# A change to a kernel

A Trainium2 kernel in Tile. Each change is traced through the code before it is run; then its result is given, and at the end why.

## The inputs

From the reference program:

~~~python
D_MODEL = 1024
BATCH = 1
SEQ = 512
DEPTH = 2
N_MIXERS = 4
EPS = 1e-6
D_FF = 2816
REL_BUCKETS = 32
REL_MAX_DIST = 2048
REL_HEADS = 8
A_HEADS = 8
A_HEAD_DIM = D_MODEL // A_HEADS
IDX_HEADS = 8
IDX_DIM = 64
TOPK_MAX = 256
Q_BLOCK = 128
A_SPLITS = (D_MODEL, 2 * D_MODEL, 3 * D_MODEL,
            3 * D_MODEL + IDX_HEADS * IDX_DIM,
            3 * D_MODEL + IDX_HEADS * IDX_DIM + IDX_DIM)
A_IN = 3 * D_MODEL + IDX_HEADS * IDX_DIM + IDX_DIM + IDX_HEADS
B_CHUNK = 128
B_HALF = 3 * D_MODEL
B_GROUPS = 8
C_KERNEL = 31
D_PAIRS = ((128, 1), (512, 4), (2048, 16))
D_NGROUPS = len(D_PAIRS)
D_HEADS = 8
D_HEAD_DIM = 64
D_BLOCK = 128
D_SPAN = D_BLOCK * max(dil for _, dil in D_PAIRS)
D_IN = 3 * D_NGROUPS * D_HEADS * D_HEAD_DIM
D_OUT = D_HEADS * D_HEAD_DIM
kernel_name = "hybrid_interleaved_dsa_gmlp_conv_dilated"
_drawn_inputs = setup_inputs
def setup_inputs(seed: int = 0) -> dict:
    key = jax.random.key(seed)
    ks = jax.random.split(key, 32)
    nrm = lambda k, shape, s: jax.random.normal(k, shape, jnp.float32) * s
    nA, nB, nC, nD = n_uses(0), n_uses(1), n_uses(2), n_uses(3)
    D = D_MODEL
    return {
        "x": nrm(ks[0], (BATCH, SEQ, D), 1.0),
        "norm_g": 1.0 + nrm(ks[1], (DEPTH, 3, D), 0.05),
        "final_g": 1.0 + nrm(ks[2], (D,), 0.05),
        "ffn_w_in": nrm(ks[3], (DEPTH, 2, D, 2 * D_FF), D ** -0.5),
        "ffn_w_out": nrm(ks[4], (DEPTH, 2, D_FF, D), D_FF ** -0.5),
        "rel_table": nrm(ks[5], (REL_BUCKETS, REL_HEADS), 0.5),
        "a_w_in": nrm(ks[6], (nA, D, A_IN), D ** -0.5),
        "a_w_out": nrm(ks[7], (nA, D, D), D ** -0.5),
        "b_w_in": nrm(ks[8], (nB, D, 2 * B_HALF), D ** -0.5),
        "b_b_in": nrm(ks[9], (nB, 2 * B_HALF), 0.02),
        "b_ln_g": 1.0 + nrm(ks[10], (nB, B_HALF), 0.05),
        "b_ln_b": nrm(ks[11], (nB, B_HALF), 0.02),
        "b_w_sp": nrm(ks[12], (nB, B_GROUPS, B_CHUNK, B_CHUNK), B_CHUNK ** -0.5),
        "b_b_sp": 1.0 + nrm(ks[13], (nB, B_GROUPS, B_CHUNK), 0.05),
        "b_w_out": nrm(ks[14], (nB, B_HALF, D), B_HALF ** -0.5),
        "c_w_pw1": nrm(ks[15], (nC, D, 2 * D), D ** -0.5),
        "c_b_pw1": nrm(ks[16], (nC, 2 * D), 0.02),
        "c_w_dw": nrm(ks[17], (nC, C_KERNEL, D), C_KERNEL ** -0.5),
        "c_b_dw": nrm(ks[18], (nC, D), 0.02),
        "c_ln_g": 1.0 + nrm(ks[19], (nC, D), 0.05),
        "c_ln_b": nrm(ks[20], (nC, D), 0.02),
        "c_w_pw2": nrm(ks[21], (nC, D, D), D ** -0.5),
        "c_b_pw2": nrm(ks[22], (nC, D), 0.02),
        "d_w_in": nrm(ks[23], (nD, D, D_IN), D ** -0.5),
        "d_w_out": nrm(ks[24], (nD, D_OUT, D), D_OUT ** -0.5),
    }
def setup_inputs(seed=0):
    import zlib
    import numpy as np
    out = dict(_drawn_inputs(seed))
    spreads = {}
    factors = {'b_b_in': 3.843, 'b_ln_g': 3.371, 'b_ln_b': 8.0, 'b_b_sp': 3.186}
    for name, (base, spread) in spreads.items():
        noise = np.random.default_rng([zlib.crc32(name.encode()), seed]).standard_normal(out[name].shape)
        drawn = base * np.exp(spread * noise) if base else spread * noise
        out[name] = __import__('jax').numpy.asarray(drawn.astype(out[name].dtype))
    for name, factor in factors.items():
        out[name] = (out[name] * factor).astype(out[name].dtype)
    return out
~~~

## The kernel

This version passes the check below. Parts that the changes do not touch are left out, as marked.

~~~python
import itertools
import math
from contextlib import ExitStack
import numpy as np
import concourse.bass as bass
import concourse.tile as tile
from concourse import mybir
from concourse.masks import make_identity
from concourse._compat import with_exitstack
F32 = mybir.dt.float32
F32R = mybir.dt.float32r
I32 = mybir.dt.int32
AF = mybir.ActivationFunctionType
ALU = mybir.AluOpType
PSUM = bass.MemoryType.PSUM
P = 128
D = 1024
S = 512
KD = D // P
NT = S // P
DFF = 2816
EPS = 1e-6
HEADS = 8
IDX_HEADS = 8
IDX_DIM = 64
TOPK = 128
BUCKETS = 32
MAX_DIST = 2048
BH = 3072
NBH = BH // P
GROUPS = 8
GT = NBH // GROUPS
MAGIC = float(0x5F3759DF)
# ... lines 34 to 94 stand in the diff
@with_exitstack
def tile_trunk(ctx: ExitStack, tc, specs_out, xT, wst, gT, rel, onehot, bu, bv, lng, lnb, wspT, bsp, out):
    nc = tc.nc
    const = ctx.enter_context(tc.tile_pool(name="const", bufs=1))
    wpool = ctx.enter_context(tc.tile_pool(name="wpool", bufs=1))
    small = ctx.enter_context(tc.tile_pool(name="small", bufs=1))
    psum = ctx.enter_context(tc.tile_pool(name="psum", bufs=1, space=PSUM))
    dram = ctx.enter_context(tc.tile_pool(name="dram", bufs=1, space=bass.MemoryType.DRAM))
    ctx.enter_context(tc.manual_schedule())
    counter = [0]
    def uname(s):
        counter[0] += 1
        return f"{s}_{counter[0]}"
    def pad(pool, size):
        pool.tile([P, size // 4], F32, name=uname("pad"))
    W = WeightStream(nc, wpool, wst)
    mm = nc.tensor.matmul
    def bank(tag="acc"):
        return psum.tile([P, 512], F32, tag=tag, bufs=4, name=uname(tag))
    H = [const.tile([P, S], F32, name=f"h{j}") for j in range(KD)]
    pad(const, 480)
    XH = [const.tile([P, S], F32R, name=f"xh{j}") for j in range(KD)]
    XL = [const.tile([P, S], F32R, name=f"xl{j}") for j in range(KD)]
    pad(const, 32)
# ... lines 119 to 125 stand in the diff
        nc.sync.dma_start(H[j], xT[j])
    ident = const.tile([P, P], F32, name="ident")
    make_identity(nc, ident)
    ones = const.tile([P, P], F32, name="ones")
    nc.vector.memset(ones, 1.0)
    ones_r = const.tile([P, P], F32R, name="ones_r")
    nc.scalar.activation(ones_r, ones, AF.Copy)
    def rsqrt(v, shape):
        i = small.tile(shape, I32, tag=f"s0_{shape[1]}", bufs=1, name=uname("nwi"))
        t = small.tile(shape, F32, tag=f"s1_{shape[1]}", bufs=1, name=uname("nwt"))
        y = small.tile(shape, F32, tag=f"nwy{shape[1]}", bufs=1, name=uname("nwy"))
        nc.vector.tensor_scalar(i, v.bitcast(I32), 1, None, op0=ALU.logical_shift_right)
        nc.vector.tensor_scalar(y.bitcast(I32), i, -1.0, MAGIC, op0=ALU.mult, op1=ALU.add)
        for _ in range(3):
            nc.vector.tensor_tensor(t, y, y, op=ALU.mult)
            nc.vector.scalar_tensor_tensor(t, t, -0.5, v, op0=ALU.mult, op1=ALU.mult)
            nc.vector.scalar_tensor_tensor(y, t, 1.5, y, op0=ALU.add, op1=ALU.mult)
        return y
    acc = [None]
    def weigh(j, norm):
        g = g_sb[:, norm, j:j + 1]
        nc.scalar.activation(XH[j], H[j], AF.Copy, scale=g)
        nc.vector.scalar_tensor_tensor(XL[j], H[j], g, XH[j].bitcast(F32), op0=ALU.mult, op1=ALU.subtract)
    def square(j, s=slice(0, S), adder=nc.vector):
        if j == 0:
            if s.start == 0:
                acc[0] = small.tile([P, S], F32, tag="acc", bufs=1, name=uname("sqacc"))
            nc.scalar.activation(acc[0][:, s], H[j][:, s], AF.Square)
        else:
            sq = small.tile([P, S], F32, tag="s0_512", bufs=1, name=uname("sq"))
            nc.scalar.activation(sq[:, s], H[j][:, s], AF.Square)
            adder.tensor_tensor(acc[0][:, s], acc[0][:, s], sq[:, s], op=ALU.add)
    def prepare(j, norm):
        weigh(j, norm)
        square(j)
    def token_scale(tag="aux"):
        ah = small.tile([P, S], F32R, tag="s0_512", bufs=1, name=uname("ah"))
        al = small.tile([P, S], F32R, tag="s1_512", bufs=1, name=uname("al"))
        nc.scalar.activation(ah, acc[0], AF.Copy)
        nc.vector.tensor_tensor(al, acc[0], ah.bitcast(F32), op=ALU.subtract)
        ps = bank(tag)
        mm(ps, ones_r, ah, start=True, stop=False)
        mm(ps, ones_r, al, start=False, stop=True)
        v = small.tile([P, S], F32, tag="ms", bufs=1, name=uname("ms"))
        nc.vector.tensor_scalar(v, ps, 1.0 / D, EPS, op0=ALU.mult, op1=ALU.add)
        return rsqrt(v, [P, S])
    def as_columns(rb):
        ps = bank("aux")
        for t in range(NT):
            nc.tensor.transpose(ps[:, t * P:(t + 1) * P], rb[:, t * P:(t + 1) * P], ident)
        c = small.tile([P, NT], F32, tag="rcol", bufs=1, name=uname("rcol"))
        nc.vector.tensor_copy(c, ps.rearrange("p (t q) -> p t q", q=P)[:, :, 0])
        return c
    def mul3(ps, w, x, first, last):
        (wh, wl), (xh, xl) = w, x
        mm(ps, wh, xh, start=first, stop=False)
        mm(ps, wh, xl, start=False, stop=False)
        mm(ps, wl, xh, start=False, stop=last)
    def x_parts(k):
        return XH[k], XL[k]
    def group(banks, cols, K, spec, parts=x_parts, hooks={}, stop=True):
        for k in range(K):
            for ps, c in zip(banks, cols):
                mul3(ps, W.take(spec(k, c)), parts(k), k == 0, stop and k == K - 1)
            if k in hooks:
                hooks[k]()
        if K in hooks:
            hooks[K]()
    def single(ps, c, K, spec, parts=x_parts):
        for k in range(K):
            mul3(ps, W.take(spec(k, c)), parts(k), k == 0, k == K - 1)
# ... lines 197 to 276 stand in the diff
        split(rel_sb, rh, rl)
        for s in (slice(0, TBW // 2), slice(TBW // 2, TBW)):
            ps = bank("aux")
            mm(ps[:HEADS, :TBW // 2], rh, oh[:, s], start=True, stop=False)
            mm(ps[:HEADS, :TBW // 2], rl, oh[:, s], start=False, stop=True)
            nc.vector.tensor_copy(rows[:, s], ps[:HEADS, :TBW // 2])
        d = dram.tile([HEADS, P, TBW], F32, name="dist")
        nc.gpsimd.dma_start(d, rows.unsqueeze(1).broadcast_to([HEADS, P, TBW]))
        return d
    def mixer_a(dist, next_norm):
        QI0 = 3 * D
        KI0 = QI0 + IDX_HEADS * IDX_DIM
        WI0 = KI0 + IDX_DIM
        def spec_a(k, c):
            if c == "kw":
                return ("a_w_in", (0,), k * P, [(0, KI0, IDX_DIM), (IDX_DIM, WI0, IDX_HEADS)])
            return ("a_w_in", (0,), k * P, [(0, c, P)])
        with ExitStack() as stack:
            ap = stack.enter_context(tc.tile_pool(name="mixa", bufs=1))
            V = [ap.tile([P, D], F32, name=f"v{t}") for t in range(NT)]
            score = {b: ap.tile([P, (b + 1) * P], F32, name=f"score{b}") for b in range(1, NT)}
            pad(ap, 352)
            rq = ap.tile([P, NT], F32, name="rq")
            caus = ap.tile([P, P], F32, name="caus")
            nc.gpsimd.memset(caus, 0.0)
            nc.gpsimd.affine_select(out=caus, in_=caus, compare_op=ALU.is_ge, fill=MASKED, base=0,
                                    pattern=[[-1, P]], channel_multiplier=1)
            mask = {0: caus}
            R = {}
            def scale():
                R["b"] = token_scale("acc")
            kw = bank()
            pq = [bank("aux") for _ in range(4)]
            group([kw] + pq, ["kw"] + [QI0 + P * i for i in range(4)], KD, spec_a, hooks={1: scale})
            rb = R["b"]
            QK = {}
            def projections(heads, tag):
                for h in heads:
                    for which in range(2):
                        ps = bank(tag)
                        for k in range(KD):
                            mul3(ps, W.take(spec_a(k, which * D + h * P)), x_parts(k), k == 0, k == KD - 1)
                            yield
                        t = ap.tile([P, S], F32, tag="qk", bufs=12, name=uname("qk"))
                        if which:
                            nc.vector.tensor_tensor(t, ps, rb, op=ALU.mult)
                        else:
                            nc.scalar.activation(t, ps, AF.Copy)
                        QK[h, which] = t
            def max8(b, m):
                m[0] = ap.tile([P, 8], F32, tag="m8", bufs=4, name=uname("m8"))
# ... lines 328 to 330 left out
            def to_mask(b):
                nc.vector.tensor_scalar(score[b], score[b], (TAKEN + NOT_CAUSAL) / 2, MASKED,
                                        op0=ALU.is_gt, op1=ALU.mult)
# ... lines 334 to 341 left out
            with tc.tile_pool(name="mixai", bufs=1) as ip:
# ... lines 343 to 347 left out
                lo, hi = slice(0, IDX_DIM), slice(IDX_DIM, P)
# ... lines 349 to 362 left out
                for i, _ in enumerate(projections(range(1), "acc")):
                    if i != KD:
                        continue
                    rc = R["c"] = as_columns(rb)
# ... lines 367 to 395 left out
                def v_half(c, tag):
                    banks = [bank(tag) for _ in range(NT)]
                    for k in range(KD):
                        wh, wl = W.take(*[spec_a(k, 2 * D + c * 512 + i * P) for i in range(4)])
                        for t in range(NT):
                            xh, xl = XH[k][:, t * P:(t + 1) * P], XL[k][:, t * P:(t + 1) * P]
# ... lines 402 to 406 left out
                    for t in range(NT):
                        nc.scalar.activation(V[t][:, c * 512:(c + 1) * 512], banks[t], AF.Copy,
                                             scale=R["c"][:, t:t + 1])
# ... lines 410 to 414 left out
            vp = stack.enter_context(tc.tile_pool(name="mixav", bufs=1))
            pad(vp, 352)
            O = {}
            first = []
# ... lines 419 to 458 left out
            def turn(h, b):
                n = (b + 1) * P
                pr, _ = prob.pop((h, b))
# ... lines 462 to 468 left out
            def values(h, b):
# ... lines 470 to 475 left out
                if b == NT - 1:
                    oh = vp.tile([P, S], F32R, name=f"oh{h}")
# ... lines 478 to 502 left out
            def finish(j, ps):
                nc.vector.tensor_tensor(H[j], ps, H[j], op=ALU.add)
                prepare(j, next_norm)
# ... lines 506 to 509 left out
            last = HEADS - 1
# ... lines 511 to 518 left out
    def mixer_b(next_norm):
        with tc.tile_pool(name="mixb", bufs=1) as bp:
            V = [bp.tile([P, BH], F32, name=f"bv{t}") for t in range(NT)]
            wT = bp.tile([P, GROUPS, P], F32, name="wT")
            wsum = bp.tile([P, GROUPS, P], F32, name="wsum")
# ... lines 524 to 531 left out
            R = {}
            with tc.tile_pool(name="mixbv", bufs=1) as vp:
# ... lines 534 to 543 left out
                for c in range(6):
                    tag = "aux" if c % 2 else "acc"
                    banks = [bank(tag) for _ in range(NT)]
                    for k in range(KD):
                        wh, wl = W.take(*[("b_w_in", (0,), k * P, [(0, BH + c * 512 + i * P, P)]) for i in range(4)])
                        for t in range(NT):
                            xh, xl = XH[k][:, t * P:(t + 1) * P], XL[k][:, t * P:(t + 1) * P]
# ... lines 551 to 571 left out
            rb = R["b"]
# ... lines 573 to 582 left out
            CH = 8
            with tc.tile_pool(name="mixbu", bufs=1) as up:
                Y = {}
                def u_part(d):
                    ps = bank("acc")
                    single(ps, d, KD, lambda k, c: ("b_w_in", (0,), k * P, [(0, c * P, P)]))
                    u = up.tile([P, S], F32, tag="u", bufs=3, name=uname("u"))
                    nc.vector.tensor_tensor(u, ps, rb, op=ALU.mult)
                    nc.scalar.activation(u, u, AF.Gelu_apprx_tanh, bias=bu_sb[:, d:d + 1])
                    return u
                def gated(d, u):
                    g = d // GT
                    W.background_until(lambda: normed[0] >= NT * (d // 4 + 1))
                    ps = bank("aux")
                    for t in range(NT):
                        mm(ps[:, t * P:(t + 1) * P], V[t][:, d * P:(d + 1) * P], wT[:, g, :], start=True, stop=True)
                    t1 = up.tile([P, P], F32, tag="t1", bufs=2, name=uname("t1"))
                    nc.vector.scalar_tensor_tensor(t1, wsum[:, g, :], lnb_sb[:, d:d + 1], bs[:, g, :],
                                                   op0=ALU.mult, op1=ALU.add)
                    y = up.tile([P, NT, P], F32, tag="y", bufs=1, name=uname("y"))
                    nc.vector.scalar_tensor_tensor(y, ps.rearrange("p (t q) -> p t q", q=P), lng_sb[:, d:d + 1],
                                                   t1.unsqueeze(1).broadcast_to([P, NT, P]),
                                                   op0=ALU.mult, op1=ALU.add)
                    yf = y.rearrange("p t q -> p (t q)")
                    nc.vector.tensor_tensor(yf, yf, u, op=ALU.mult)
                    yh = up.tile([P, S], F32R, tag="byh", bufs=CH + 1, name=uname("byh"))
                    yl = up.tile([P, S], F32R, tag="byl", bufs=CH + 1, name=uname("byl"))
                    split(yf, yh, yl)
                    Y[d] = (yh, yl)
                def out_part(ch):
                    d0 = ch * CH
                    last = d0 + CH == NBH
                    def spec(k, c):
                        return ("b_w_out", (0,), (d0 + k) * P, [(0, c * P, P)])
                    banks = {j: bank("acc") for j in range(4)} if last else {}
                    if last:
                        group(banks.values(), range(4), CH, spec, lambda k: Y[d0 + k])
                    for j in range(KD):
                        if j not in banks:
                            banks[j] = bank("aux" if last else "acc")
                            single(banks[j], j, CH, spec, lambda k: Y[d0 + k])
                        nc.vector.tensor_tensor(H[j], banks[j], H[j], op=ALU.add)
                        if last:
                            prepare(j, next_norm)
                u, lag = {}, 2
                for d in range(NBH + lag):
                    if d < NBH:
                        u[d] = u_part(d)
                    if d >= lag:
                        gated(d - lag, u.pop(d - lag))
                    if d > lag and (d - lag) % CH == 0:
                        out_part((d - lag) // CH - 1)
                out_part(NBH // CH - 1)
    def into(norm):
        return lambda j, s: prepare(j, norm)
    def behind(k):
        if k + 1 < KD:
            weigh(k + 1, 0)
# ... lines 641 to 701 stand in the diff
    m = np.arange(TBW)
    d = np.maximum(S - 1 - m, 0)
    half = BUCKETS // 2
    df = np.maximum(d, 1).astype(np.float32)
    large = half + (np.log(df / np.float32(half)) / np.float32(math.log(MAX_DIST / half))
                    * np.float32(BUCKETS - half)).astype(np.int32)
    b = np.where(d < half, d, np.minimum(large, BUCKETS - 1))
    return (np.arange(BUCKETS)[:, None] == b[None, :]).astype(np.float32)
def kernel(**inputs):
    import concourse.bacc as bacc
    from concourse.bass_utils import run_bass_kernel_spmd
    a = {k: np.asarray(v) for k, v in inputs.items()}
    c = np.ascontiguousarray
    gains = np.concatenate([a["norm_g"].reshape(6, D), a["final_g"].reshape(1, D)], axis=0)
    arrays = {
        "xT": c(a["x"][0].T.reshape(KD, P, S)),
        "wst": np.zeros((N_LOADS, P, LOAD * P), np.float32),
        "gT": c(gains.reshape(7, KD, P).transpose(2, 0, 1)),
        "rel": c(a["rel_table"]),
        "onehot": _buckets(),
        "bu": c(a["b_b_in"][0, :BH].reshape(NBH, P).T),
        "bv": c(a["b_b_in"][0, BH:]),
        "lng": c(a["b_ln_g"][0].reshape(NBH, P).T),
# ... lines 725 to 729 left out
    aps = [nc.dram_tensor(f"in_{n}", v.shape, mybir.dt.from_np(v.dtype), kind="ExternalInput").ap()
           for n, v in arrays.items()]
    out = nc.dram_tensor("out_0", (KD, P, S), F32, kind="ExternalOutput").ap()
    specs = []
    with tile.TileContext(nc) as tc:
        tile_trunk(tc, specs, *aps, out)
    wst = arrays["wst"].reshape(N_LOADS, P, LOAD, P)
    for i, (name, lead, r0, cols) in enumerate(specs):
        w = a[name][lead]
        for to, frm, n in cols:
            wst[i // LOAD, :, i % LOAD, to:to + n] = w[r0:r0 + P, frm:frm + n]
    r = run_bass_kernel_spmd(nc, [{f"in_{n}": v for n, v in arrays.items()}], core_ids=[0])
    got = r.results[0]["out_0"]
    return c(got.reshape(D, S).T).reshape(1, S, D)
~~~

## The check

Each version is built for the chip and then run in the instruction-level simulator with its race detector on. The run must end, and the outputs must be finite and agree with the reference within bounds. A version can fail by a data race, a semaphore race, a deadlock, NaN or inf, wrong values, a read of memory that it has not written, or a refusal by the build. The simulator fills memory that was never written with NaN and refuses most reads of bytes that still belong to an earlier tile. Tile gives a tile its slot at its first write; tiles of one tag take their slots in the order in which the code first writes them, while other ready work may be reordered; a deadlock over slots is found when the kernel is built.

## Change 1, to the kernel above

~~~diff
--- before.py
+++ after.py
@@ -34,61 +34,150 @@
 NOT_CAUSAL = -3.0e38
 TAKEN = -3.3e38
 MASKED = -3.0e38
-CONV = 4
 LOAD = 8
-N_PIECES = 4 * 528 + 296 + 576 + 88
-N_LOADS = N_PIECES // LOAD
+HALF = S // 2
+CHUNKS = (3, 4, 3)
+FFN_PLAN = "PPPP" + "SSS" + "P" * 8 + "SSSS" + "P" * 8 + "SSS" + "P" * 6
+PLAN = FFN_PLAN + "P" * 37 + FFN_PLAN + FFN_PLAN + "P" * 72 + FFN_PLAN + "P" * 6
+N_LOADS = sum(4 if k == "S" else 1 for k in PLAN)
+N_PIECES = N_LOADS * LOAD
 TBW = 640
 class WeightStream:
-    AHEAD = 5
-    LOADS_AHEAD = 3
+    RINGS = {"raw": 4, "r22": 1, "w": 3, "x": 2}
+    FORMS = 7
     def __init__(self, nc, pool, dram):
         self.nc, self.pool, self.dram = nc, pool, dram
+        self.spool = None
         self.specs = []
+        self.loads, self.units = [], []
+        for kind in PLAN:
+            base, n = len(self.units), len(self.loads)
+            if kind == "P":
+                self.loads.append(("raw", base))
+                self.units.append(("P", n, 0))
+            else:
+                self.loads += [("raw", base + 4), ("raw", base + 4), ("r22", base + 6), ("raw", base + 5)]
+                self.units += [("F", n, f) for f in range(self.FORMS)]
+        self.used = {r: [] for r in self.RINGS}
         self.raw, self.conv = {}, {}
+        self.sum = None
         self.loaded = self.converted = 0
+        self.current, self.at = -1, LOAD
+        self.half_done = False
         self.background = []
         self.pops = 1
         self.lo_engine = nc.vector
-    def load_first(self, between):
-        self._load_to(1, between)
+    def _free(self, ring, below):
+        used, n = self.used[ring], self.RINGS[ring]
+        return len(used) < n or used[-n] < below
     def _load_to(self, n, between=None):
         while self.loaded < min(n, N_LOADS):
             i = self.loaded
-            t = self.pool.tile([P, LOAD * P], F32, tag="raw", bufs=self.LOADS_AHEAD + 1, name=f"raw{i}")
+            ring, last = self.loads[i]
+            if not self._free(ring, self.converted) or (ring == "r22" and self.spool is None):
+                return
+            if ring == "r22":
+                t = self.spool.tile([P, LOAD * P], F32, tag="r22", bufs=1, name=f"raw{i}")
+            else:
+                t = self.pool.tile([P, LOAD * P], F32, tag="raw", bufs=4, name=f"raw{i}")
+            self.used[ring].append(last)
             if between is None:
                 self.nc.sync.dma_start(t, self.dram[i])
             else:
-                half = CONV * P
+                half = LOAD // 2 * P
                 self.nc.sync.dma_start(t[:, :half], self.dram[i, :, :half])
                 between()
                 self.nc.sync.dma_start(t[:, half:], self.dram[i, :, half:])
             self.raw[i] = t
             self.loaded += 1
+    def _parts(self, u, ring):
+        pool = self.pool if ring == "w" else self.spool
+        hi = pool.tile([P, LOAD * P], F32R, tag=ring + "hi", bufs=self.RINGS[ring], name=f"whi{u}")
+        lo = pool.tile([P, LOAD * P], F32R, tag=ring + "lo", bufs=self.RINGS[ring], name=f"wlo{u}")
+        self.used[ring].append(u)
+        self.conv[u] = (hi, lo)
+        return hi, lo
+    def _split(self, src, hi, lo, s=slice(0, LOAD * P)):
+        self.nc.scalar.activation(hi[:, s], src[:, s], AF.Copy)
+        self.lo_engine.tensor_tensor(lo[:, s], src[:, s], hi[:, s].bitcast(F32), op=ALU.subtract)
+    def start(self, between):
+        self._load_to(1, between)
+    def first_half(self):
+        hi, lo = self._parts(0, "w")
+        self._split(self.raw[0], hi, lo, slice(0, LOAD // 2 * P))
+        self.converted = 1
+    def _source(self, i, f):
+        r11, r21, r22, r12 = (self.raw.get(i + j) for j in range(4))
+        tt = self.nc.vector.tensor_tensor
+        if f == 0:
+            return r11
+        if f == 1:
+            self.sum = self.spool.tile([P, LOAD * P], F32, tag="wsum", bufs=1, name=f"wsum{i}")
+            tt(self.sum, r21, r22, op=ALU.add)
+            return self.sum
+        if f == 2:
+            tt(self.sum, self.sum, r11, op=ALU.subtract)
+            return self.sum
+        if f == 3:
+            return r12
+        if f == 4:
+            tt(r21, r11, r21, op=ALU.subtract)
+            return r21
+        if f == 5:
+            tt(r12, r12, self.sum, op=ALU.subtract)
+            return r12
+        return r22
     def _convert_to(self, n):
-        while self.converted < min(n, N_PIECES // CONV):
-            c = self.converted
-            i, part = divmod(c * CONV, LOAD)
-            self._load_to(i + self.LOADS_AHEAD + (part > 0))
-            src = self.raw[i][:, part * P:(part + CONV) * P]
-            hi = self.pool.tile([P, CONV * P], F32R, tag="whi", bufs=self.AHEAD + 1, name=f"whi{c}")
-            lo = self.pool.tile([P, CONV * P], F32R, tag="wlo", bufs=self.AHEAD + 1, name=f"wlo{c}")
-            self.nc.scalar.activation(hi, src, AF.Copy)
-            self.lo_engine.tensor_tensor(lo, src, hi.bitcast(F32), op=ALU.subtract)
-            self.conv[c] = (hi, lo)
-            self.conv.pop(c - self.AHEAD - 1, None)
+        while self.converted < min(n, len(self.units)):
+            u = self.converted
+            kind, i, f = self.units[u]
+            if kind == "F" and self.spool is None:
+                break
+            self._load_to(self.loaded + 4)
+            rings = [r for r in ("w", "x")[:1 if kind == "P" else 2] if self._free(r, self.current)]
+            if not rings:
+                break
+            src = self.raw[i] if kind == "P" else self._source(i, f)
+            hi, lo = self._parts(u, rings[0])
+            if kind == "P" and u < 3:
+                for h in range(2):
+                    self._split(src, hi, lo, slice(h * LOAD // 2 * P, (h + 1) * LOAD // 2 * P))
+            else:
+                self._split(src, hi, lo)
+            self.conv.pop(u - 8, None)
+            self.raw.pop(i - 8, None)
             self.converted += 1
-            for _ in range(min(self.pops, len(self.background))):
-                self.background.pop(0)()
+            self._load_to(self.loaded + 4)
+            if kind == "P":
+                for _ in range(min(2 * self.pops, len(self.background))):
+                    self.background.pop(0)()
+    def _next(self):
+        self.current += 1
+        u = self.current
+        if u:
+            self._convert_to(u + 1 + min(4, u + 1))
+        assert self.converted > u
+        return u
     def take(self, *specs):
-        at = len(self.specs)
-        c, off = divmod(at, CONV)
-        assert off + len(specs) <= CONV
-        self._convert_to(c + min(self.AHEAD, c + 1))
+        if self.at == LOAD:
+            u, self.at = self._next(), 0
+            assert self.units[u][0] == "P"
+        if self.current == 0 and self.at == LOAD // 2:
+            self._split(self.raw[0], *self.conv[0], slice(LOAD // 2 * P, LOAD * P))
+            self._convert_to(2)
+        s = slice(self.at * P, (self.at + len(specs)) * P)
+        self.at += len(specs)
+        assert self.at <= LOAD
         self.specs += specs
-        hi, lo = self.conv[c]
-        s = slice(off * P, (off + len(specs)) * P)
+        hi, lo = self.conv[self.current]
         return hi[:, s], lo[:, s]
+    def form(self, f, specs):
+        assert self.at == LOAD
+        u = self._next()
+        assert self.units[u][0] == "F" and self.units[u][2] == f
+        if f == 0:
+            self.specs += specs
+        return self.conv[u]
     def background_until(self, done):
         while not done():
             self.background.pop(0)()
@@ -119,7 +208,7 @@
     pad(small, 32)
     g_sb = const.tile([P, 7, KD], F32, name="g_sb")
     nc.gpsimd.dma_start(g_sb, gT)
-    W.load_first(lambda: nc.sync.dma_start(H[0], xT[0]))
+    W.start(lambda: nc.sync.dma_start(H[0], xT[0]))
     for j in range(1, KD):
         if j in (2, 4, 6):
             W._load_to(j // 2 + 1)
@@ -197,80 +286,193 @@
     def split(src, hi, lo):
         nc.scalar.activation(hi, src, AF.Copy)
         nc.vector.tensor_tensor(lo, src, hi.bitcast(F32), op=ALU.subtract)
-    def ffn(layer, which, finish, hooks=None, parts=1):
+    def scale_columns(ps):
+        for t in range(NT):
+            mm(ps[:, t:t + 1], acc[0][:, t * P:(t + 1) * P], ones[:, :1], start=True, stop=True)
+        v = small.tile([P, NT], F32, tag="vcol", bufs=1, name=uname("vcol"))
+        nc.vector.tensor_scalar(v, ps[:, :NT], 1.0 / D, EPS, op0=ALU.mult, op1=ALU.add)
+        return rsqrt(v, [P, NT])
+    def scale_rows(rc, ps):
+        for t in range(NT):
+            mm(ps[:, t * P:(t + 1) * P], rc[:, t:t + 1].broadcast_to([P, P]), ident, start=True, stop=True)
+        rb = small.tile([P, S], F32, tag="nwy512", bufs=1, name=uname("rb"))
+        rh = small.tile([P, S], F32, tag="ms", bufs=1, name=uname("rh"))
+        nc.scalar.activation(rb, ps, AF.Copy)
+        nc.scalar.activation(rh, ps, AF.Copy, scale=0.5)
+        return rb, rh
+    def ffn(layer, which, norm, finish, begin=None, hooks=None, parts=1):
         NJ = DFF // P
-        half = NJ // 2
+        KP = KD // 2
+        n1, n2 = slice(0, HALF), slice(HALF, S)
         with tc.tile_pool(name=uname("ffn"), bufs=1) as fp:
+            W.spool = fp
+            TH = [fp.tile([P, 4, HALF], F32R, name=uname("th")) for _ in range(KP)]
+            TL = [fp.tile([P, 4, HALF], F32R, name=uname("tl")) for _ in range(KP)]
+            def gate_tile():
+                return fp.tile([P, 2, S], F32, tag="gate", bufs=2, name=uname("gate"))
+            def y_tiles():
+                return (fp.tile([P, 2, S], F32R, tag="yh", bufs=4, name=uname("yh")),
+                        fp.tile([P, 2, S], F32R, tag="yl", bufs=4, name=uname("yl")))
+            if begin:
+                begin(y_tiles())
+            def sums(kp):
+                xg, t = gate_tile(), gate_tile()
+                for i in range(2):
+                    k = 2 * kp + i
+                    nc.scalar.activation(xg[:, i], H[k], AF.Copy, scale=g_sb[:, norm, k:k + 1])
+                tt = nc.gpsimd.tensor_tensor
+                tt(t[:, 0, n1], xg[:, 0, n2], xg[:, 0, n1], op=ALU.subtract)
+                tt(t[:, 0, n2], xg[:, 1, n2], xg[:, 0, n2], op=ALU.subtract)
+                tt(t[:, 1, n1], xg[:, 1, n2], t[:, 0, n1], op=ALU.subtract)
+                tt(t[:, 1, n2], xg[:, 1, n1], t[:, 1, n1], op=ALU.subtract)
+                split(t.rearrange("p a b -> p (a b)"), TH[kp].rearrange("p a b -> p (a b)"),
+                      TL[kp].rearrange("p a b -> p (a b)"))
+            def right(f, kp):
+                if f in (0, 3, 5):
+                    k, s = ((2 * kp, n1), (2 * kp + 1, n1), (2 * kp + 1, n2))[(0, 3, 5).index(f)]
+                    return XH[k][:, s], XL[k][:, s]
+                i = {1: 0, 4: 1, 2: 2, 6: 3}[f]
+                return TH[kp][:, i], TL[kp][:, i]
             def spec_in(k, c):
                 return ("ffn_w_in", (layer, which), k * P, [(0, c * P, P)])
-            def activate(psg, psu, rb):
-                gs = fp.tile([P, S], F32, tag="gs", bufs=2, name=uname("gs"))
-                us = fp.tile([P, S], F32, tag="us", bufs=2, name=uname("us"))
-                sg = fp.tile([P, S], F32, tag="sg", bufs=2, name=uname("sg"))
-                a = fp.tile([P, S], F32, tag="a", bufs=2, name=uname("a"))
-                nc.vector.tensor_tensor(gs, psg, rb, op=ALU.mult)
-                nc.scalar.activation(sg, gs, AF.Silu)
-                nc.vector.tensor_tensor(us, psu, rb, op=ALU.mult)
-                nc.vector.tensor_tensor(a, sg, us, op=ALU.mult)
-                yh = fp.tile([P, S], F32R, tag="yh", bufs=half + 1, name=uname("yh"))
-                yl = fp.tile([P, S], F32R, tag="yl", bufs=half + 1, name=uname("yl"))
-                split(a, yh, yl)
-                return yh, yl
-            rb = [None]
+            def spec_pairs(pair):
+                return [spec_in(2 * kp + odd, col + pair + p)
+                        for odd, col in ((0, 0), (0, NJ), (1, NJ), (1, 0)) for p in range(2) for kp in range(KP)]
+            R, Y, later = {}, [], []
+            def as_y(g):
+                yh, yl = y_tiles()
+                flat = "p a b -> p (a b)"
+                nc.scalar.activation(yh.rearrange(flat), g.rearrange(flat), AF.Copy)
+                later.append(lambda: nc.vector.tensor_tensor(yl.rearrange(flat), g.rearrange(flat),
+                                                             yh.rearrange(flat).bitcast(F32), op=ALU.subtract))
+                Y.append((yh, yl))
+            def step():
+                for _ in range(min(1, len(later))):
+                    later.pop(0)()
+            def flush():
+                while later:
+                    later.pop(0)()
+            def plain_pairs(banks, g):
+                for i in range(2):
+                    nc.vector.tensor_tensor(g[:, i], banks[2 * i], R["b"], op=ALU.mult)
+                nc.scalar.activation(g, g, AF.Silu)
+                def up():
+                    for i in range(2):
+                        nc.vector.tensor_tensor(g[:, i], g[:, i], banks[2 * i + 1], op=ALU.mult)
+                later.append(up)
+                later.append(lambda: as_y(g))
+            def two_pairs(pair, tag, between=()):
+                A, B, C = bank(tag), bank(tag), bank(tag)
+                g = gate_tile()
+                specs = spec_pairs(pair)
+                copies = {}
+                def product(f, ps, first, last):
+                    wh, wl = W.form(f, specs)
+                    for p in range(2):
+                        for kp in range(KP):
+                            s = slice((p * KP + kp) * P, (p * KP + kp + 1) * P)
+                            mul3(ps[:, p * HALF:(p + 1) * HALF], (wh[:, s], wl[:, s]), right(f, kp),
+                                 first and kp == 0, last and kp == KP - 1)
+                def copy(name, ps):
+                    copies[name] = fp.tile([P, S], F32, tag=name, bufs=1, name=uname(name))
+                    nc.scalar.activation(copies[name], ps, AF.Copy)
+                def halves(x):
+                    return x.rearrange("p (q n) -> p q n", n=HALF)
+                between = list(between)
+                def tick():
+                    if between:
+                        between.pop(0)()
+                    step()
+                product(0, A, True, True)
+                copy("m1", A)
+                tick()
+                product(1, C, True, True)
+                copy("m5", C)
+                tick()
+                product(2, A, False, True)
+                copy("u2", A)
+                tick()
+                product(3, B, True, True)
+                nc.vector.tensor_tensor(g[:, :, n1], halves(B), halves(copies["m1"]), op=ALU.add)
+                tick()
+                product(4, A, False, True)
+                copy("u3", A)
+                nc.gpsimd.tensor_tensor(copies["u3"], copies["u3"], copies["m5"], op=ALU.add)
+                tick()
+                product(5, C, False, True)
+                nc.vector.tensor_tensor(g[:, :, n2], halves(C), halves(copies["u2"]), op=ALU.add)
+                nc.gpsimd.tensor_tensor(g, g, R["b"].unsqueeze(1).broadcast_to([P, 2, S]), op=ALU.mult)
+                tick()
+                product(6, A, False, True)
+                flush()
+                def up():
+                    nc.vector.tensor_tensor(g[:, :, n1], g[:, :, n1], halves(A), op=ALU.mult)
+                    nc.vector.tensor_tensor(g[:, :, n2], g[:, :, n2], halves(copies["u3"]), op=ALU.mult)
+                later.append(lambda: nc.scalar.activation(g, g, AF.Silu))
+                later.append(up)
+                later.append(lambda: as_y(g))
             def scale():
-                rb[0] = token_scale()
-            for hf in range(2):
-                Y = []
-                p0 = hf * half
-                if hf == 0:
-                    banks = [bank() for _ in range(4)]
-                    group(banks, [0, NJ, 1, NJ + 1], KD, spec_in,
-                          hooks=hooks or {3: scale})
-                    pend = [banks[:2], banks[2:]]
-                else:
-                    pend = []
-                def activate_one():
-                    if pend and rb[0] is not None:
-                        Y.append(activate(*pend.pop(0), rb[0]))
-                for p in range(p0 + len(pend), p0 + half):
-                    tag = "aux" if (p // 2) % 2 else "acc"
-                    psg, psu = bank(tag), bank(tag)
-                    single(psg, p, KD, spec_in)
-                    if rb[0] is None:
-                        W.lo_engine = nc.gpsimd
-                        scale()
-                    elif p == 6:
-                        W.lo_engine = nc.vector
-                    if p > 2:
-                        activate_one()
-                    single(psu, NJ + p, KD, spec_in)
-                    if p > 2:
-                        activate_one()
-                    pend.append((psg, psu))
-                while pend:
-                    activate_one()
+                R["ps"] = R.get("ps") or bank("aux")
+                R["c"] = scale_columns(R["ps"])
+            def spread():
+                R["b"], R["h"] = scale_rows(R["c"], R["ps"])
+            banks = [bank() for _ in range(4)]
+            group(banks, [0, NJ, 1, NJ + 1], KD, spec_in,
+                  hooks={k: lambda k=k: (hooks[k]() if hooks else None, k == 3 and not hooks and scale(),
+                                         k == 5 and not hooks and spread(), k % 2 and sums(k // 2))
+                         for k in range(KD)})
+            g0 = gate_tile()
+            if hooks:
+                R["ps"] = bank("aux")
+            done, n_dp = 0, 0
+            for ci, dps in enumerate(CHUNKS):
+                p0, Y[:] = done, []
+                done += 2 * dps
+                if ci == 0:
+                    done += 2
+                for i in range(dps):
+                    pair = 2 + 2 * n_dp
+                    between = ()
+                    if n_dp == 0:
+                        between = [scale, spread, lambda: plain_pairs(banks, g0)]
+                        between = between if hooks else between[2:]
+                    two_pairs(pair, "acc" if n_dp % 2 else "aux", between)
+                    n_dp += 1
+                flush()
+                n_k = done - p0
+                tag0 = "acc" if n_dp % 2 else "aux"
+                tag1 = "aux" if n_dp % 2 else "acc"
                 def spec_out(k, c, p0=p0):
                     return ("ffn_w_out", (layer, which), (p0 + k) * P, [(0, c * P, P)])
-                n = S // (parts if hf else 1)
+                end = ci == len(CHUNKS) - 1
+                if end:
+                    W.spool = None
+                n = S // (parts if end else 1)
                 for at in range(0, S, n):
                     s = slice(at, at + n)
-                    for j in range(KD):
-                        ps = bank("aux" if (j // 2) % 2 else "acc")
-                        single(ps[:, s], j, half, spec_out, lambda k: (Y[k][0][:, s], Y[k][1][:, s]))
-                        nc.vector.scalar_tensor_tensor(H[j][:, s], ps[:, s], 0.5, H[j][:, s], op0=ALU.mult,
-                                                       op1=ALU.add)
-                        if hf:
+                    def y_parts(k):
+                        return Y[k // 2][0][:, k % 2, s], Y[k // 2][1][:, k % 2, s]
+                    def add(j, ps):
+                        t = gate_tile()[:, 0]
+                        nc.vector.tensor_tensor(t[:, s], ps[:, s], R["h"][:, s], op=ALU.mult)
+                        nc.vector.tensor_tensor(H[j][:, s], H[j][:, s], t[:, s], op=ALU.add)
+                        if end:
                             finish(j, s)
-    def load_table():
-        pad(bp, 416)
+                    first = [bank(tag0) for _ in range(4)]
+                    group([ps[:, s] for ps in first], range(4), n_k, spec_out, y_parts)
+                    for j in range(4):
+                        add(j, first[j])
+                    for j in range(4, KD):
+                        ps = bank(tag1)
+                        single(ps[:, s], j, n_k, spec_out, y_parts)
+                        add(j, ps)
+    def load_table(oh_sb):
         rel_sb = bp.tile([BUCKETS, HEADS], F32, name="rel_sb")
-        oh_sb = bp.tile([BUCKETS, TBW], F32, name="oh_sb")
         nc.gpsimd.dma_start(rel_sb, rel)
         nc.gpsimd.dma_start(oh_sb, onehot)
         return rel_sb, oh_sb
-    def bias_rows(rel_sb, oh_sb):
+    def bias_rows(rel_sb, oh_sb, oh):
         rows = bp.tile([HEADS, TBW], F32, name="rows")
-        oh = bp.tile([BUCKETS, TBW], F32R, name="oh")
         rh = bp.tile([BUCKETS, HEADS], F32R, name="rh")
         rl = bp.tile([BUCKETS, HEADS], F32R, name="rl")
         nc.scalar.activation(oh, oh_sb, AF.Copy)
@@ -641,61 +843,63 @@
         square(k, adder=nc.gpsimd)
         if k == 3:
             dist.append(bias_rows(*table))
-    W._convert_to(1)
+    W.first_half()
     weigh(0, 0)
     with tc.tile_pool(name="bias", bufs=1) as bp:
-        table, dist = load_table(), []
-        ffn(0, 0, into(1), {k: lambda k=k: behind(k) for k in range(KD)})
+        table, dist = [], []
+        def begin(spare):
+            oh, oh_sb = (t.rearrange("p a b -> p (a b)")[:BUCKETS, :TBW] for t in spare)
+            table.extend(load_table(oh_sb.bitcast(F32)))
+            table.append(oh)
+        ffn(0, 0, 0, into(1), begin, {k: lambda k=k: behind(k) for k in range(KD)})
     mixer_a(dist[0], 2)
-    ffn(0, 1, into(3))
-    ffn(1, 0, into(4))
+    ffn(0, 1, 2, into(3))
+    ffn(1, 0, 3, into(4))
     mixer_b(5)
-    with tc.tile_pool(name="outp", bufs=1) as op:
-        pad(op, 480)
-        HG = op.tile([P, KD, S], F32, name="hg")
-        sq = op.tile([P, S], F32, name="last_sq")
-        parts = 2
-        nt = NT // parts
-        def finish(j, s):
-            if j < KD - 1:
-                square(j, s)
-            else:
-                nc.scalar.activation(sq[:, s], H[j][:, s], AF.Square)
-            nc.scalar.activation(HG[:, j, s], H[j][:, s], AF.Copy, scale=g_sb[:, 6, j:j + 1])
-            if s.start and j < 2:
-                (norm_scale if j == 0 else norm_rest)(slice(0, s.start), False)
-        R = {}
-        def norm_scale(s, end):
-            sums = [bank("aux") for _ in range(nt)]
-            for part in (acc[0], sq):
-                for t in range(nt):
-                    at = s.start + t * P
-                    mm(sums[t][:, :1], part[:, at:at + P], ones[:, :1], start=part is not sq, stop=part is sq)
-            v = op.tile([P, nt], F32, tag="v", bufs=1, name=uname("v"))
-            for t in range(nt):
-                nc.vector.tensor_scalar(v[:, t:t + 1], sums[t][:, :1], 1.0 / D, EPS, op0=ALU.mult, op1=ALU.add)
-            R["c"] = rsqrt(v, [P, nt])
-        def norm_rest(s, end):
-            rc = R["c"]
-            ps = bank("aux")
+    parts = 2
+    nt = NT // parts
+    sq = []
+    def finish(j, s):
+        if j < KD - 1:
+            square(j, s)
+        else:
+            if not sq:
+                sq.append(small.tile([P, S], F32, tag="s1_512", bufs=1, name="last_sq"))
+            nc.scalar.activation(sq[0][:, s], H[j][:, s], AF.Square)
+        nc.scalar.activation(H[j][:, s], H[j][:, s], AF.Copy, scale=g_sb[:, 6, j:j + 1])
+        if s.start and j < 2:
+            (norm_scale if j == 0 else norm_rest)(slice(0, s.start), False)
+    R = {}
+    def norm_scale(s, end):
+        sums = [bank("aux") for _ in range(nt)]
+        for part in (acc[0], sq[0]):
             for t in range(nt):
                 at = s.start + t * P
-                mm(ps[:, at:at + P], rc[:, t:t + 1].broadcast_to([P, P]), ident, start=True, stop=True)
-            rb = op.tile([P, S], F32, tag="last_rb", bufs=1, name=uname("last_rb"))
-            nc.scalar.activation(rb[:, s], ps[:, s], AF.Copy)
-            for j in range(KD):
-                o = HG[:, j, s]
-                if end and j not in (0, 3, 6):
-                    nc.vector.tensor_tensor(o, o, ps[:, s], op=ALU.mult)
-                else:
-                    nc.gpsimd.tensor_tensor(o, o, rb[:, s], op=ALU.mult)
-                if j % 2:
-                    queue = nc.gpsimd if not end else nc.sync if j % 4 == 1 else nc.scalar
-                    queue.dma_start(out[j - 1:j + 1, :, s].rearrange("j p s -> p j s"), HG[:, j - 1:j + 1, s])
-        ffn(1, 1, finish, parts=parts)
-        tail = slice(S - S // parts, S)
-        norm_scale(tail, True)
-        norm_rest(tail, True)
+                mm(sums[t][:, :1], part[:, at:at + P], ones[:, :1], start=part is not sq[0], stop=part is sq[0])
+        v = small.tile([P, nt], F32, tag="v", bufs=1, name=uname("v"))
+        for t in range(nt):
+            nc.vector.tensor_scalar(v[:, t:t + 1], sums[t][:, :1], 1.0 / D, EPS, op0=ALU.mult, op1=ALU.add)
+        R["c"] = rsqrt(v, [P, nt])
+    def norm_rest(s, end):
+        rc = R["c"]
+        ps = bank("aux")
+        for t in range(nt):
+            at = s.start + t * P
+            mm(ps[:, at:at + P], rc[:, t:t + 1].broadcast_to([P, P]), ident, start=True, stop=True)
+        rb = small.tile([P, S], F32, tag="nwy512", bufs=1, name=uname("last_rb"))
+        nc.scalar.activation(rb[:, s], ps[:, s], AF.Copy)
+        for j in range(KD):
+            o = H[j][:, s]
+            if end and j not in (0, 3, 6):
+                nc.vector.tensor_tensor(o, o, ps[:, s], op=ALU.mult)
+            else:
+                nc.gpsimd.tensor_tensor(o, o, rb[:, s], op=ALU.mult)
+            queue = nc.gpsimd if not end else nc.sync if j % 2 else nc.scalar
+            queue.dma_start(out[j, :, s], o)
+    ffn(1, 1, 5, finish, parts=parts)
+    tail = slice(S - S // parts, S)
+    norm_scale(tail, True)
+    norm_rest(tail, True)
     assert len(W.specs) == N_PIECES
     specs_out += W.specs
 def _buckets():
~~~

### Trace

1. The hunks, in diff order.
- `WeightStream`: rings `raw` 4, `r22` 1, `w` 3, `x` 2; `PLAN` fixes the load order; `_source` builds seven weight combinations from four loads; `take` and `form` consume units.
- `W.start` replaces `W.load_first`.
- `scale_columns` and `scale_rows`: one PSUM bank; small tags `vcol`, `nwy512`, `ms`.
- `ffn`: tiles `TH`/`TL`, tags `gate` (2), `yh`/`yl` (4), `m1`, `m5`, `u2`, `u3`; seven products into banks A, B, C.
- `load_table`/`bias_rows`: the one-hot tiles borrow a y slot.
- Tail: `H` is scaled in place and written out; `last_sq` on `s1_512`, `last_rb` on `nwy512`.

2. Do the piece counts agree? The opening `group` takes 8·4 = 32 pieces, which is 4 "P". Each "S" is 4 loads of 8 = 32, and `spec_pairs` gives 4·2·4 = 32. `CHUNKS` gives n_k = 2+6 = 8, 8 and 6, in total 22 = `NJ`. The output chunks take 64, 64 and 48 pieces, that is 8, 8 and 6 "P". The last ffn with `parts=2` needs 48 more, which the trailing `"P" * 6` supplies. Mixer A is 37·8 = 296 and mixer B 72·8 = 576, the old constants. The counts agree.

3. Can the load rings lock? Before form 0 all earlier units are converted, so `_free("raw", self.converted)` admits r11, r21 and r12. `r22` has last use base+6 of the preceding "S", also converted. In `_convert_to`, `w` needs `used[-3] < current`; for a form unit the two `x` slots are added. Unit u itself finds a slot, because at most the units before it hold them. In the last chunk `W.spool = None` stops "F" units, and the next ffn sets it before they are needed. Nothing locks here.

4. Space, in the first ffn, with the bias pool open. const: 49152 + 512 + 224 + 1536 = 51424. wpool: 16384 + 24576 = 40960. small: 5·2048 plus about 400 = 10640. ffn pool: `TH`/`TL` 32768, gate 8192, y 32768, x ring 16384, r22 4096, wsum 4096, four copies 8192, in total 106496. bias: 2560 + 96 = 2656. The sum is about 212176, against about 208 KiB. It fits, narrowly, on the visible allocations.

5. Gate slots. `sums` uses both tiles and is finished by k=7. `g0` is written in `plain_pairs`, and its `up` and `as_y` run in that and the next tick. Pair 1 writes `g` after product 3. In pair 2 the ticks run silu, `up`, `as_y` and the `yl` subtraction of pair 1; pair 2's own `g` takes the slot `g0` left. `add` comes after `flush()`. No slot waits on a later reader.

6. PSUM slots. In the first ffn the aux banks are first written as A, `R["ps"]`, C, B: four slots. Pair 2 uses acc after `plain_pairs` has its `up` done. The `A` of pair 1 is last read in `up` at tick 2 of pair 2, before pair 3 uses aux. The four slots suffice.

7. Do the products form the right sums? With r11, r12 the gate weights for even and odd k, r21, r22 the up weights: C11 = M1+M2, U2 = M1+M6, U3 = U2+M7, C12 = U2+(M5+M3), C21 = U3+M4, C22 = U3+M5. `right` maps 1→0, 4→1, 2→2, 6→3, matching the `t` layout written by `sums`. The algebra is sound, provided A really accumulates products 0, 2, 4, 6 and C accumulates 1 and 5.

8. Does it accumulate? Bank A is `[P, 512]` fp32, exactly 2 KiB. `product(0, A, True, True)` loops `for p in range(2)`, `for kp in range(KP)`, and passes `first and kp == 0` as start. So p=0 starts on columns 0–255 and runs kp 0..3, twelve matmuls. Then p=1, kp=0 issues another start on columns 256–511 of that same bank. The Trainium skill's PSUM page states that a `first_mm` matmul clears the written bits, not the data, over the whole bank on the quadrants it writes. Columns 0–255 now hold M1 with bits clear; columns 256–511 end with bits set.

9. `copy("m1", A)` still reads M1 for both halves, since data is kept and ScalarE leaves the bits alone. Then `product(2, A, False, True)`: its first matmul for p=0 has start False onto clear bits. The same page says such a matmul overwrites. M1 is replaced on columns 0–255, and the remaining eleven matmuls add, leaving M6 alone. For p=1 the bits are set, giving M1+M6. So `u2` lacks M1 for the first pair member.

10. Could something set those bits again before product 2? Of PSUM accesses, between them stand only writes into C, the `scale` and `spread` matmuls into `R["ps"]`, and engine reads. C and `R["ps"]` are other live tiles, hence other banks. Nothing restores them.

11. The loss spreads. Products 4 and 6 then add to M6, so U3 and C21 lack M1 too. Bank C has the same shape: product 1 starts twice, so `product(5, C, False, True)` overwrites M5 for p=0. Bank B has one product and is right. For p=0, gate n2, up n1 and up n2 are wrong; gate n1 is right, as it uses the copy `m1`. The tail's `norm_scale` keeps a separate bank per t for its interleaved starts; `product` has no such separation.

12. Is the damage large? Each of the ten `two_pairs` calls per ffn has it, so 10 of 22 hidden blocks are wrong in all four ffns. M1 and M5 are full-size partial products. Every value stays finite.

13. Remaining places. Each VectorE instruction that reads PSUM in `two_pairs` has one PSUM input (`halves(B)`, `halves(C)`, `halves(A)`), and the gpsimd ones take only SBUF. `scale_columns` starts four times in one bank but each column is one fp32 matmul call that nothing later accumulates on, so it is unharmed. In the tail `square` reads `H` before the in-place gain, and part 1 touches other columns.

14. Weighing: the bit clearing is fixed by program order on one engine, so it happens on every schedule, and it raises no error. The narrow space total is the only other concern and it sums under the limit. The expected result is a run that ends with finite outputs far from the reference.

Verdict before the run: it gives wrong values (chance of passing: 6 in 100).

### Result

The version deadlocked.

~~~text
DeadlockException: Deadlock detected!
Tile aux_1409_18824 (needed by I-18826, InstMatmult from kernel.py::878) is waiting for a slot of tag 'aux' of pool 'psum' (bufs=4); all of that tag's slots are held by aux_1404_18731, aux_1405_18732, aux_1406_18733, aux_1408_18823.
If the tiles on a line above must be live at the same time, raise bufs= for their tag or give some of them another tag.
  line 938, in kernel: with tile.TileContext(nc) as tc:
~~~

## Trying a fix

The pair `aux_1408`, `aux_1409` is `sums` in `norm_scale`; I-18826 is the first matmul into the second bank. Ten `two_pairs` calls make `tag0` "aux" in the last chunk. In its second part `first` takes 1403 to 1406, `add(0)` takes number 1407 for its gate tile, and `finish(0, s)` calls `norm_scale`. Only 1403 is free by then: 1404 to 1406 wait for `add` 1 to 3, which come later in program order. The change's `tag0` with the kept `bank("aux")` sets it off. `norm_scale` needs two banks outside `first`. All "acc" banks have been added by then and at the tail, so one tag change serves both calls. Steps 8 to 11 hold as well: `product` starts twice in one bank, so only p=0 may start.

~~~diff
--- before.py
+++ after.py
@@ -373,5 +373,5 @@
                             s = slice((p * KP + kp) * P, (p * KP + kp + 1) * P)
                             mul3(ps[:, p * HALF:(p + 1) * HALF], (wh[:, s], wl[:, s]), right(f, kp),
-                                 first and kp == 0, last and kp == KP - 1)
+                                 first and p == 0 and kp == 0, last and kp == KP - 1)
                 def copy(name, ps):
                     copies[name] = fp.tile([P, S], F32, tag=name, bufs=1, name=uname(name))
@@ -872,5 +872,5 @@
     R = {}
     def norm_scale(s, end):
-        sums = [bank("aux") for _ in range(nt)]
+        sums = [bank("acc") for _ in range(nt)]
         for part in (acc[0], sq[0]):
             for t in range(nt):
~~~

Both `sums` banks now come from "acc", whose readers all stand earlier; `norm_rest` finds two "aux" slots, since banks 0 and 1 of `first` are added. In `product` the p=0 start clears the whole bank, so p=1 overwrites on clear bits and later products add to both halves. Left risks are the narrow space total of step 4, numerical bounds with the seven-product scheme, and a fault in the tail or in unprinted lines that the build never reached. Chance of passing: 77 in 100.

The patched version stopped with an error in the simulator.

~~~text
RuntimeError: I-416: start=False matmul into aux_39_393 outside an open accumulation group in that PSUM bank (none started, already stopped, or the data belongs to another group): missing start=True?
~~~

### A second try, on top of the first

The deadlock is gone and the simulator now runs, but the first try's `product` line fell short. A is written by 24 matmuls in product 0, and I-416 lies 23 numbers after `aux_39_393`. That is too near for product 2, so it is very likely the p=1, kp=0 matmul, number 13: p=0 ended with stop=True at kp 3, and p=1 then came with start=False. Here the simulator demands an open group for start=False. Products 2, 4, 5 and 6 make the same slip by continuing groups whose stop was given. Holding a group open would need reads before its stop. The sure repair is one closed group per product and half, as `gated` has per t, with U2 = M1+M6, U3 = U2+M7 and the sums with M3, M4, M5 formed in SBUF.

~~~diff
--- before.py
+++ after.py
@@ -373,5 +373,5 @@
                             s = slice((p * KP + kp) * P, (p * KP + kp + 1) * P)
                             mul3(ps[:, p * HALF:(p + 1) * HALF], (wh[:, s], wl[:, s]), right(f, kp),
-                                 first and p == 0 and kp == 0, last and kp == KP - 1)
+                                 first and kp == 0, last and kp == KP - 1)
                 def copy(name, ps):
                     copies[name] = fp.tile([P, S], F32, tag=name, bufs=1, name=uname(name))
@@ -390,22 +390,26 @@
                 copy("m5", C)
                 tick()
-                product(2, A, False, True)
+                product(2, A, True, True)
                 copy("u2", A)
+                nc.gpsimd.tensor_tensor(copies["u2"], copies["u2"], copies["m1"], op=ALU.add)
                 tick()
                 product(3, B, True, True)
                 nc.vector.tensor_tensor(g[:, :, n1], halves(B), halves(copies["m1"]), op=ALU.add)
                 tick()
-                product(4, A, False, True)
+                product(4, A, True, True)
                 copy("u3", A)
-                nc.gpsimd.tensor_tensor(copies["u3"], copies["u3"], copies["m5"], op=ALU.add)
+                nc.gpsimd.tensor_tensor(copies["u3"], copies["u3"], copies["u2"], op=ALU.add)
                 tick()
-                product(5, C, False, True)
+                product(5, C, True, True)
                 nc.vector.tensor_tensor(g[:, :, n2], halves(C), halves(copies["u2"]), op=ALU.add)
+                nc.gpsimd.tensor_tensor(g[:, :, n2], g[:, :, n2], halves(copies["m5"]), op=ALU.add)
                 nc.gpsimd.tensor_tensor(g, g, R["b"].unsqueeze(1).broadcast_to([P, 2, S]), op=ALU.mult)
                 tick()
-                product(6, A, False, True)
+                product(6, A, True, True)
+                nc.vector.tensor_tensor(copies["u2"], A, copies["u3"], op=ALU.add)
+                nc.gpsimd.tensor_tensor(copies["u3"], copies["u3"], copies["m5"], op=ALU.add)
                 flush()
                 def up():
-                    nc.vector.tensor_tensor(g[:, :, n1], g[:, :, n1], halves(A), op=ALU.mult)
+                    nc.vector.tensor_tensor(g[:, :, n1], g[:, :, n1], halves(copies["u2"]), op=ALU.mult)
                     nc.vector.tensor_tensor(g[:, :, n2], g[:, :, n2], halves(copies["u3"]), op=ALU.mult)
                 later.append(lambda: nc.scalar.activation(g, g, AF.Silu))
~~~

Every matmul group of `product` now starts and stops on its own half, so no start=False matmul meets a closed group and cleared bits do no harm. No tile is added. `u2` carries U3+M4 until `up`, which the next pair's second tick emits before its own `copy("u2", A)`, so the slot does not lock. Left are the numerical bounds and faults further on in the simulator that the stop at I-416 hid, such as a race or an odd read in the tail. Chance of passing: 80 in 100.

The patched version passed the check.

The pass confirms both parts together: "acc" banks for `sums`, and groups closed per product and half. It cures both faults, though it was not run on a chip. It gives up the accumulation across products in PSUM, which now happens in SBUF. The first cause's "only p=0 may start" is too strict: in the patched version p=1 starts too, safely, because no later product adds to that bank without a start of its own. The first try's line, where p=1 overwrites on clear bits and later products add, agrees with the Trainium skill's PSUM page, on which the flag for the last matmul has no observable effect. The check refused it all the same, because p=0 had stopped. The move of the sums to SBUF therefore answers the simulator's group rule, and it cures the overwrite as well.

## Why change 1 failed

Tile's rule decides the deadlock: a tile waits at its first write for a slot, and under `tc.manual_schedule()`, which fixes each engine's order, a read queued on its engine behind work that waits for that slot cannot free one. Before the change, `"aux" if (j // 2) % 2 else "acc"` put j = 0 and 1 in "acc", and each bank was read straight after its product.

The second fault has two rules. The Trainium skill's PSUM page has a start clear the written bits of the whole bank on the quadrants it writes, and the simulator refuses start=False, as `mul3` issues it here, once a group has stopped. The first is a rule of the chip and the second one of the check.

On a chip. The build stops while the instructions are being ordered, so no program exists and nothing reaches a chip.

The trace in hindsight. Step 6 is where the deadlock was missed. "The four slots suffice" was shown for the first ffn's opening pairs only, yet stood for the whole kernel. No later step counted the PSUM slots of the output chunks, and step 11 quoted the tail's `norm_scale` for its separate banks per t without asking which tag they use or what else holds it. Step 13 looked at the tail only for read order. Step 14 therefore erred in expecting a run that ends and in calling space the only other concern.

The overwrite of steps 8 to 11 follows from the PSUM page's rule on `first_mm` and the printed `first and kp == 0`. No run showed its wrong values: the failing version never got past the build, and the first try had altered the start. What that run did show is that the simulator also refuses a start=False matmul, as `mul3` issues it here, after a stop that leaves no group open in that PSUM bank. Step 9 took `product(2, A, False, True)` as a plain overwrite and did not ask whether the stop of product 0 had closed the group, so step 14's "it raises no error" does not carry over to the check. The space sum of step 4 recounts correctly for the visible allocations, and the patched version adds no tile.

To carry over. When a change regroups products so that several PSUM banks stay unread together, count the slots of their tag at every callback that runs between the first read and the last, in the last chunk and last part as well as the first. When products accumulate in one bank across reads, follow each start and each stop too.
